# A change to a kernel

A Trainium2 kernel in raw Bass. Each change is traced through the code before it is run; then its result is given, and at the end why.

## The inputs

From the reference program:

~~~python
D_MODEL = 1024
BATCH = 1
SEQ = 256
DEPTH = 2
N_MEM = 256
EPS = 1e-6
ATTN_HEADS = 8
ATTN_KV_HEADS = 2
ATTN_REP = ATTN_HEADS // ATTN_KV_HEADS
ATTN_HEAD_DIM = 64
ATTN_WIDTH = ATTN_HEADS * ATTN_HEAD_DIM
ATTN_KV_WIDTH = ATTN_KV_HEADS * ATTN_HEAD_DIM
WINDOW = 128
ATTN_BLOCK = 128
S5_WIDTH = 512
S5_GROUP = 16
S5_GROUPS = S5_WIDTH // S5_GROUP
S5_STATE = 64
S5_DT_MIN = 0.001
S5_DT_MAX = 0.1
SSD_INNER = D_MODEL
SSD_HEAD_DIM = 64
SSD_HEADS = SSD_INNER // SSD_HEAD_DIM
SSD_GROUPS = 2
SSD_STATE = 64
SSD_CONV = 4
SSD_CHUNK = 128
SSD_CONV_DIM = SSD_INNER + 2 * SSD_GROUPS * SSD_STATE
N_BRANCH = 3
IN_COLS = ATTN_WIDTH + 2 * ATTN_KV_WIDTH + S5_WIDTH + SSD_INNER + SSD_CONV_DIM + SSD_HEADS + N_BRANCH * D_MODEL
XA_HEADS = 4
XA_HEAD_DIM = 64
XA_WIDTH = XA_HEADS * XA_HEAD_DIM
PEER_HEADS = 8
PEER_KEY_DIM = 256
PEER_N_KEYS = 128
PEER_N_EXPERTS = PEER_N_KEYS * PEER_N_KEYS
PEER_TOPK = 16
PEER_TOKEN_BLOCK = 128
~~~

The reference program's inputs, by name, type and shape:

~~~text
x: float32 [1, 256, 1024]
mem: float32 [1, 256, 1024]
norm_mix: float32 [2, 1024]
w_in: float32 [2, 1024, 6672]
attn_sinks: float32 [2, 8]
s5_lambda_re: float32 [2, 32, 64]
s5_lambda_im: float32 [2, 32, 64]
s5_log_dt: float32 [2, 32]
s5_b_re: float32 [2, 32, 64, 16]
s5_b_im: float32 [2, 32, 64, 16]
s5_c_re: float32 [2, 32, 16, 64]
s5_c_im: float32 [2, 32, 16, 64]
s5_d: float32 [2, 512]
s5_glu_a: float32 [2, 512, 1024]
s5_glu_b: float32 [2, 512, 1024]
ssd_conv_w: float32 [2, 4, 1280]
ssd_conv_b: float32 [2, 1280]
ssd_dt_bias: float32 [2, 16]
ssd_a_log: float32 [2, 16]
ssd_d: float32 [2, 16]
ssd_norm: float32 [2, 1024]
w_attn_out: float32 [2, 512, 1024]
w_ssd_out: float32 [2, 1024, 1024]
w_o: float32 [2, 1024, 1024]
norm_xattn: float32 [2, 1024]
norm_mem: float32 [2, 1024]
xa_wq: float32 [2, 1024, 256]
xa_wkv: float32 [2, 1024, 512]
xa_wo: float32 [2, 256, 1024]
norm_ffn: float32 [2, 1024]
peer_wq: float32 [2, 1024, 2048]
peer_k1: float32 [2, 128, 128]
peer_k2: float32 [2, 128, 128]
peer_u: float32 [2, 16384, 1024]
peer_v: float32 [2, 16384, 1024]
norm_final: float32 [1024]
~~~

## The kernel

This version passes the check below. Parts that the changes do not touch are left out, as marked.

~~~python
from contextlib import ExitStack
import math
import numpy as np
import concourse.bass as bass
from concourse import mybir
from concourse.alu_op_type import AluOpType as ALU
F32, F32R, U32, I32 = mybir.dt.float32, mybir.dt.float32r, mybir.dt.uint32, mybir.dt.int32
ACT = mybir.ActivationFunctionType
AX = mybir.AxisListType
P = 128
D = 1024
SEQ = 256
TT = SEQ // P
KT = D // P
HALF = 512
EPS = 1e-6
HEADS, KVH, REP, HD = 8, 2, 4, 64
# ... lines 18 to 20 left out
PH, TOPK, NKEYS = 8, 16, 128
EXPERTS = NKEYS * NKEYS
MAGIC = 12582912.0
TWO_PI = 6.283185
# ... lines 25 to 37 stand in the diff
_at = 0
for _name, _n in (("lr", 16), ("li", 16), ("ldt", 16), ("bre", 256), ("bim", 256), ("cre", 256), ("cim", 256),
                  ("s5d", 4), ("convw", 40), ("convb", 10), ("g_mix", 8), ("g_x", 8), ("g_mem", 8), ("g_ssd", 8),
# ... lines 41 to 52 left out
class Signal:
    def __init__(self, sem, per, pre=0):
        self.sem, self.per, self.pre = sem, per, pre
    def at(self, layer, k):
        return layer * self.per + (k + self.pre)
def build(nc, depth, x_d, mem_d, units_d, wq_d, par_d, const_d, gffn_d, gfin_d, table_d, memT_d, out_d):
    ctx = ExitStack()
    with ctx:
        def sb(name, shape, dt=F32):
            return ctx.enter_context(nc.sbuf_tensor(name, shape, dt))
        def sig(name, per, pre=0):
            return Signal(ctx.enter_context(nc.semaphore(name)), per, pre)
# ... lines 65 to 68 left out
        ring = sb("ring", [P, RING, UNIT])
        w_hi, w_lo = sb("w_hi", [P, RING, UNIT], F32R), sb("w_lo", [P, RING, UNIT], F32R)
        h_hi, h_lo = sb("h_hi", [P, KT, SEQ], F32R), sb("h_lo", [P, KT, SEQ], F32R)
        b_hi, b_lo = sb("b_hi", [P, KT, SEQ], F32R), sb("b_lo", [P, KT, SEQ], F32R)
# ... lines 73 to 75 left out
        zs = sb("zs", [P, TT, D])
        uT = sb("uT", [P, 4, SEQ])
        gnat = uT[:, :, :].rearrange("p a b -> p (a b)")
        kvx = sb("kvx", [P, 2 * HALF])
# ... lines 80 to 82 left out
        def pr(name):
            return par[:, COLS[name][0]:COLS[name][1]]
        def cut(t, start, *shape):
            n = int(np.prod(shape))
            v = t[:, start:start + n]
            if len(shape) == 2:
                v = v.rearrange("p (a b) -> p a b", b=shape[1])
            if len(shape) == 3:
                v = v.rearrange("p (a b c) -> p a b c", b=shape[1], c=shape[2])
            return v
# ... lines 93 to 97 left out
        qT, kT, vN = cut(arena, 4896, REP, SEQ), cut(arena, 5920, SEQ), cut(arena, 2048, TT, P)
        kxT, vx = cut(kvx, 0, 2, SEQ), cut(kvx, HALF, TT, SEQ)
        Zr, Zi, Cr, Ci = (cut(arena, 512 * i, S5TILES, 32) for i in range(4))
        Zflat = [cut(arena, 512 * i, 4 * P) for i in range(2)]
        xbcT, xbcC = cut(arena, 2304, 10, SEQ + 3), cut(arena, 13824, 10, SEQ)
        bb = cut(arena, 15136, 3, 256)
        S5N = 4 * SEQ
        rot_r, rot_i, tmp1, tmp2 = (cut(arena, 4896 + i * S5N, 4, SEQ) for i in range(4))
# ... lines 106 to 112 stand in the diff
        xdec, bN, s0 = cut(arena, 8192, D), cut(arena, 9216, P), cut(arena, 9344, HALF)
        cbm, ytmp = cut(arena, 9856, 4, P), cut(arena, 10368, D)
        sgate = cut(arena, 8192, 2, HALF)
        mergedT = cut(arena, 11392, KT, SEQ)
        memN = cut(arena, 0, TT, D)
# ... lines 118 to 123 stand in the diff
        sk, skw = cut(gates, 512, 2 * TT, NKEYS), cut(gates, 1024, 2 * TT, NKEYS)
# ... lines 125 to 131 stand in the diff
            _free[0] += n
            assert _free[0] <= 798
            return cut(small, _free[0] - n, *shape)
# ... lines 135 to 144 left out
        layer_base = tiny(1)
# ... lines 146 to 154 left out
        eid = sb("eid", [P, 16])
        idx_next = sb("idx_next", [P, TT, 16], U32)
# ... lines 157 to 162 stand in the diff
        gnat_in = sig("gnat_in", 16)
        unit_in = [sig(f"unit_in{r}", 16 * UNITS // RING) for r in range(RING)]
        wq_in = sig("wq_in", 16 * PH)
# ... lines 166 to 169 left out
        xT_full, hT_ready = sig("xT_full", 16, 4), sig("hT_ready", 16, 4)
        hi_ready, lo_ready, unit_used = sig("hi_ready", UNITS), sig("lo_ready", UNITS), sig("unit_used", UNITS)
        proj_free = [sig("proj_free0", 27), sig("proj_free1", 26)]
        score_full, score_read = sig("score_full", 4), sig("score_read", 1)
# ... lines 174 to 180 stand in the diff
        bb_ready, frames_ready = sig("bb_ready", 1), sig("frames_ready", 1)
        zT_full, zT_ready = sig("zT_full", 2), sig("zT_ready", 2)
# ... lines 183 to 199 left out
        wq_hi, wq_lo = sig("wq_hi", PH), sig("wq_lo", PH)
        qh_full, qh_ready = sig("qh_full", PH), sig("qh_ready", PH)
        sk_full, sk_ready = sig("sk_full", PH), sig("sk_ready", PH)
# ... lines 203 to 212 left out
        def _(sp):
            sp.dma_start(par[:, :], par_d[0]).then_inc(par_in.sem, 16)
            sp.dma_start(arena[:, 0:TT * D].rearrange("p (t d) -> p t d", t=TT),
                         mem_d.rearrange("b (t p) d -> p (b t) d", p=P)).then_inc(mem_in.sem, 16)
            sp.dma_start(x[:, :, :], x_d.rearrange("b (t p) d -> p (b t) d", p=P)).then_inc(x_in.sem, 16)
# ... lines 218 to 229 stand in the diff
                        unit_in[n % RING].sem, 16)
                    if n == U_SSD:
                        sp.wait_ge(xn_ready.sem, xn_ready.at(L, 4))
                        sp.dma_start(gnat, gffn_d[L].partition_broadcast(P)).then_inc(gnat_in.sem, 16)
                        sp.dma_start(wq, wq_d[L * PH].rearrange("p (k c) -> p k c", k=TT)).then_inc(wq_in.sem, 16)
                with sp.Fori(1, PH) as h:
# ... lines 236 to 241 stand in the diff
            sp.dma_start(gnat, gfin_d.partition_broadcast(P)).then_inc(gnat_in.sem, 16)
            sp.wait_ge(xn_ready.sem, xn_ready.at(depth, 2))
            sp.dma_start(out_d.rearrange("b (t p) d -> p (b t) d", p=P), xn[:, :, :]).then_inc(out_done.sem, 16)
            sp.wait_ge(out_done.sem, 16)
            for n in range(RING):
                sp.wait_ge(unit_in[n].sem, unit_in[n].per * depth + 16)
            sp.wait_ge(par_in.sem, 16 * (depth + 1))
        @block.gpsimd
        def _(pool):
# ... lines 251 to 262 left out
            def into_tiles(dst, src, scale):
                for g in range(2):
                    last = nc.gpsimd.tensor_scalar(
# ... lines 266 to 268 left out
            with pool.Fori(0, depth) as L:
                def weights_lo(n0, n1):
                    for n in range(n0, n1):
# ... lines 272 to 296 stand in the diff
        @block.tensor
        def _(pe):
            wq_h, wq_l = (t[:, 0:2, :].rearrange("p a b -> p (a b)") for t in (w_hi, w_lo))
            def product(out, a, b, start, stop):
                nc.tensor.matmul(out, a[0], b[0], start=start, stop=False)
                nc.tensor.matmul(out, a[0], b[1], start=False, stop=False)
                return nc.tensor.matmul(out, a[1], b[0], start=False, stop=stop)
            def transposes(xn_at, full):
                for tt in range(TT):
                    pe.wait_ge(xn_ready.sem, xn_at(tt + 1))
                    for half in range(2):
                        for i in range(4):
# ... lines 309 to 316 stand in the diff
                    for kt in range(KT):
                        q = slice(kt * SEQ + half * P, kt * SEQ + (half + 1) * P)
                        m = product(PJ[0][:, half * SEQ:(half + 1) * SEQ], (wq_h[:, q], wq_l[:, q]),
# ... lines 320 to 322 left out
                for tt in range(TT):
                    for half in range(2):
                        r = 2 * tt + half
# ... lines 326 to 332 stand in the diff
                        pe.wait_ge(diag_ready.sem, diag_ready.at(L, h * (TT * TOPK) + (n + 1)))
                        for half in range(2):
                            m = nc.tensor.matmul(M[2 * tt + half][:, :], diag[:, k % 4, :],
# ... lines 336 to 377 stand in the diff
                    columns_T(J_QKVUX + n, U_QKVUX + 2 * n, hT)
# ... lines 379 to 386 stand in the diff
                        m = nc.tensor.matmul(M[G][:, j * P:(j + 1) * P], qT[g, j, 0:P], kT[g, 0:P], start=True, stop=True)
# ... lines 388 to 425 left out
                for n in range(6, 8):
                    columns_T(J_QKVUX + n, U_QKVUX + 2 * n, hT)
                s5_outputs(0)
                s5_inputs(2)
# ... lines 430 to 448 stand in the diff
                for G in range(KVH):
# ... lines 450 to 453 left out
                pe.wait_ge(wdt_ready.sem, wdt_ready.at(L, 1))
# ... lines 455 to 588 left out
                transposes(lambda k: xn_ready.at(L, 6 + k), xT_full)
                pe.wait_ge(hT_ready.sem, hT_ready.at(L, 16))
                peer_scores(L, 0)
# ... lines 592 to 598 stand in the diff
            def norm_root(need, done):
                act.wait_ge(ms_ready.sem, need)
                A(root, ms, ACT.Sqrt).then_inc(root_ready.sem, 1)
            def sin_cos(frac, s, c, hs, sign):
# ... lines 603 to 608 left out
                return A(c, hs, ACT.Copy, scale=-2.0, bias=1.0)
# ... lines 610 to 619 stand in the diff
                        if n >= RING:
                            act.wait_ge(unit_used.sem, unit_used.at(L, n - RING + 1))
                        A(w_hi[:, n % RING, :], ring[:, n % RING, :], ACT.Copy).then_inc(hi_ready.sem, 1)
                        made[0] = n + 1
                def evac(j, out, func=ACT.Copy, **kw):
                    weights_hi(UNITS_OF_JOB[j] + 3)
                    act.wait_ge(unit_used.sem, unit_used.at(L, UNITS_OF_JOB[j]))
                    n = out.shape
# ... lines 628 to 634 stand in the diff
                    act.drain()
# ... lines 636 to 638 left out
                    A(turn, phi, ACT.Copy, bias=MAGIC).then_inc(phi_ready.sem, 1)
                def trig(c):
                    act.wait_ge(frac_ready.sem, frac_ready.at(L, c + 1))
                    if c >= 2:
                        act.wait_ge(state_ready.sem, state_ready.at(L, c - 1))
# ... lines 644 to 659 stand in the diff
                trig(1)
                turns(2)
                for tt in range(TT):
                    act.wait_ge(max_ready.sem, max_ready.at(L, tt + 1))
                    s = (sc0, sc1)[tt]
# ... lines 665 to 679 stand in the diff
                A(b_hi[:, 4:8, :], uT[:, :, :], ACT.Gelu_apprx_tanh)
                act.drain()
                A(uT[:, :, :], uT[:, :, :], ACT.Gelu_apprx_tanh).then_inc(ys5_gelu.sem, 1)
                evac(J_Z + 2, zs[:, 0, HALF:D], ACT.Silu)
                evac(J_Z + 3, zs[:, 1, HALF:D], ACT.Silu)
                for G in range(2):
                    act.wait_ge(pT_full.sem, pT_full.at(L, G + 1))
                    A(pT0[:, G * HALF:(G + 1) * HALF], M[2 + G][:, :], ACT.Copy).then_inc(pT_ready.sem, 1)
                act.wait_ge(dt_arg.sem, dt_arg.at(L, 1))
                A(sp_e, sp_a, ACT.Exp, scale=-1.0)
                A(nega, pr("alog"), ACT.Exp).then_inc(dt_exp.sem, 1)
                act.wait_ge(dt_one.sem, dt_one.at(L, 1))
                A(sp_l, sp_d, ACT.Ln).then_inc(dt_log.sem, 1)
                for q in range(4):
                    act.wait_ge(pT_full.sem, pT_full.at(L, 3 + q))
                    A(pT1[:, q // 2, (q % 2) * HALF:(q % 2 + 1) * HALF], M[q][:, :], ACT.Copy).then_inc(pT_ready.sem, 1)
# ... lines 696 to 701 left out
                for c in range(2):
                    for half in range(2):
                        act.wait_ge(xs_full.sem, xs_full.at(L, 2 * c + half + 1))
                        A(xsn[:, c, half * HALF:(half + 1) * HALF], M[2 * c + half][:, :], ACT.Copy).then_inc(xs_ready.sem, 1)
# ... lines 706 to 740 left out
                for tt in range(TT):
                    act.wait_ge(mxx_ready.sem, mxx_ready.at(L, tt + 1))
                    for h in range(XH):
                        A(scx[:, tt, h, :], M[2 * tt + h // 2][:, (h % 2) * SEQ:(h % 2 + 1) * SEQ], ACT.Exp,
                          scale=HD ** -0.5, bias=mxx[:, tt, h:h + 1], accum_out=sumx[:, tt, h:h + 1])
                    A(small[:, 799:800], small[:, 799:800], ACT.Copy).then_inc(expx_ready.sem, 1)
                    act.drain()
                for tt in range(TT):
                    for kb in range(TT):
                        act.wait_ge(pTx_full.sem, pTx_full.at(L, 2 * tt + kb + 1))
                        A(pTx[:, tt, :, :].rearrange("p h k -> p (h k)")[:, kb * HALF:(kb + 1) * HALF],
                          M[(4, 0)[tt] + kb][:, :], ACT.Copy).then_inc(pTx_ready.sem, 1)
                assert made[0] == UNITS
                def peer_hi(h):
                    act.wait_ge(wq_in.sem, wq_in.at(L, h * 16 + 16))
                    A(w_hi[:, 0:2, :], wq, ACT.Copy).then_inc(wq_hi.sem, 1)
                def peer_out(h):
                    act.wait_ge(qh_full.sem, qh_full.at(L, h + 1))
                    A(qh, PJ[0][:, :].rearrange("p (a t) -> p a t", a=2), ACT.Copy).then_inc(qh_ready.sem, 1)
                    act.wait_ge(sk_full.sem, sk_full.at(L, h + 1))
                    A(sk, PJ[1][:, :].rearrange("p (r k) -> p r k", r=4), ACT.Copy).then_inc(sk_ready.sem, 1)
                def peer_exp(h, tt):
                    act.wait_ge(top_ready.sem, top_ready.at(L, h * TT + (tt + 1)))
# ... lines 764 to 769 stand in the diff
                        act.wait_ge(dot_ready.sem, dot_ready.at(L, h * (TT * TOPK) + (n + 1)))
# ... lines 771 to 776 left out
                        A(diag[:, k % 4, :], ident, ACT.Copy, scale=act_w[:, k:k + 1]).then_inc(diag_ready.sem, 1)
                        if k == 12 and more:
# ... lines 779 to 784 stand in the diff
                    peer_out(h + 1)
# ... lines 786 to 789 left out
                act.wait_ge(unit_used.sem, unit_used.at(L, U_XO))
# ... lines 791 to 804 left out
        def _(dve):
            V = nc.vector
            TS, TTn, STT = V.tensor_scalar, V.tensor_tensor, V.scalar_tensor_tensor
            def bc(ap, axis, shape):
                return ap.unsqueeze(axis).to_broadcast(shape)
            def norm_sums(src):
# ... lines 811 to 814 left out
                TS(ms, ssq, 1.0 / D, EPS, ALU.mult, ALU.add).then_inc(ms_ready.sem, 1)
            def norm_rows(src, root_at, gain=None):
# ... lines 817 to 819 left out
                for tt in range(TT):
                    if gain is None:
                        TS(xn[:, tt, :], src[:, tt, :], rstd[:, tt:tt + 1], None, ALU.mult).then_inc(xn_ready.sem, 1)
# ... lines 823 to 825 left out
            def norm(src, root_at, gain=None):
                norm_sums(src)
                norm_rows(src, root_at, gain)
            def cut_in_two(hi, lo, v):
# ... lines 830 to 850 stand in the diff
                dve.drain()
                TS(e_n, e_n, MAGIC, -126.0, ALU.subtract, ALU.max)
# ... lines 853 to 861 left out
                for c in (1 / 720, 1 / 120, 1 / 24, 1 / 6, 0.5, 1.0):
                    dve.drain()
                    STT(e_p, e_p, c, e_f, ALU.add, ALU.mult)
# ... lines 865 to 870 stand in the diff
                TTn(th, pr("li"), dts5, ALU.mult)
                dve.drain()
                TS(th2pi, th, 1.0 / (2 * math.pi), None, ALU.mult)
                dve.drain()
                TS(t16a, th2pi, MAGIC, MAGIC, ALU.add, ALU.subtract)
                dve.drain()
                TTn(ang, th2pi, t16a, ALU.subtract).then_inc(s5_arg.sem, 1)
                exp_exact(mag, la)
# ... lines 879 to 894 stand in the diff
                for half in range(2):
# ... lines 896 to 948 left out
            def publish(L, h, tt):
# ... lines 950 to 953 left out
                V.tensor_copy(idx[:, tt, :], idx_next[:, tt, :]).then_inc(idx_ready.sem, 1)
                dve.drain()
            def query_rest(L, h):
                dve.wait_ge(wq_hi.sem, wq_hi.at(L, h + 1))
                TTn(w_lo[:, 0:TT, :], wq, w_hi[:, 0:TT, :].bitcast(F32), ALU.subtract).then_inc(wq_lo.sem, 1)
            def peer_head(L, h, more, convert):
                for tt in range(TT):
                    for k in range(TOPK):
# ... lines 962 to 968 left out
                        if more and k == 3:
                            if tt == 0:
                                dve.wait_ge(sk_ready.sem, sk_ready.at(L, h + 2))
# ... lines 972 to 978 left out
                            query_rest(L, h + 2)
# ... lines 980 to 985 stand in the diff
                        i = TTn(x[:, tt, c], x[:, tt, c], M[2 * tt + half][:, :], ALU.add)
# ... lines 987 to 989 left out
            with dve.Fori(0, depth) as L:
# ... lines 991 to 993 left out
                def fractions(c):
                    dve.wait_ge(phi_ready.sem, phi_ready.at(L, c + 1))
                    STT(turn, turn, MAGIC, phi, ALU.subtract, ALU.subtract).then_inc(frac_ready.sem, 1)
# ... lines 997 to 1034 left out
                TTn(wdt_lo[:, :], pr("wdt"), wdt_hi[:, :].bitcast(F32), ALU.subtract).then_inc(wdt_ready.sem, 1)
# ... lines 1036 to 1052 left out
                dve.drain()
                for tt in range(TT):
# ... lines 1055 to 1065 stand in the diff
                        ys5_pre.sem, 1)
                for c in range(4):
# ... lines 1068 to 1094 left out
                    if c == 0:
                        for tt in range(TT):
# ... lines 1097 to 1101 left out
                            s = (sc0, sc1)[tt]
                            TTn(s, s, bc(sums[:, tt, :], 2, [P, HEADS, P * (tt + 1)]), ALU.mult).then_inc(p_ready.sem, 1)
# ... lines 1104 to 1111 stand in the diff
                    for c in range(10):
                        src = xbcT[:, c, k:k + SEQ]
# ... lines 1114 to 1122 left out
                def attention_out(tt):
                    dve.wait_ge(o_full.sem, o_full.at(L, tt + 1))
                    ts = slice(tt * P, (tt + 1) * P)
# ... lines 1126 to 1128 left out
                TTn(b_lo[:, 4:8, :], uT[:, :, :], b_hi[:, 4:8, :].bitcast(F32), ALU.subtract).then_inc(ys5_ready.sem, 1)
# ... lines 1130 to 1218 left out
                for i in range(4):
# ... lines 1220 to 1227 left out
                    last = cut_in_two(b_hi[:, 2 * i:2 * i + 2, :], b_lo[:, 2 * i:2 * i + 2, :], m)
# ... lines 1229 to 1252 left out
                for tt in range(TT):
                    dve.wait_ge(ox_full.sem, ox_full.at(L, tt + 1))
                    ts = slice(tt * P, (tt + 1) * P)
# ... lines 1256 to 1299 left out
def lay_out(a, depth):
    f = lambda n: np.asarray(a[n])[:depth]
    w_in = f("w_in")
    L = depth
    def tiles(w):
        l, k, n = w.shape
        return w.reshape(l, k // P, P, n // P, P).transpose(0, 3, 2, 1, 4)
    def by_tiles(w, per):
        t = tiles(w)
        l, n, p, k, c = t.shape
        return t.reshape(l, n // per, per, p, k * c).transpose(0, 1, 3, 2, 4).reshape(l, n // per, P, UNIT)
    def by_rows(w, kts, cols):
        l, k, n = w.shape
        t = w.reshape(l, k // (kts * P), kts, P, n // cols, cols).transpose(0, 4, 1, 3, 2, 5)
        return t.reshape(l, -1, P, UNIT)
    q = w_in[:, :, 0:512].reshape(L, D, KVH, REP, HD).transpose(0, 1, 3, 2, 4).reshape(L, D, 512)
    k, v = w_in[:, :, 512:640], w_in[:, :, 640:768]
    u, z, xbc = w_in[:, :, 768:1280], w_in[:, :, 1280:2304], w_in[:, :, 2304:3584]
    wdt, gat = w_in[:, :, 3584:3600], w_in[:, :, 3600:6672]
    wao = f("w_attn_out").reshape(L, KVH, REP, HD, D).transpose(0, 2, 1, 3, 4).reshape(L, 512, D)
# ... lines 1320 to 1326 stand in the diff
    assert units.shape[1] == UNITS
    units = np.concatenate([units.reshape(L * UNITS, P, UNIT), np.zeros((RING, P, UNIT), np.float32)])
# ... lines 1329 to 1358 left out
def program(nc, arrays, depth):
    aps = [nc.dram_tensor(f"in_{n}", v.shape, F32, kind="ExternalInput").ap() for n, v in arrays.items()]
    out = nc.dram_tensor("out", (1, SEQ, D), F32, kind="ExternalOutput").ap()
    memT_d = nc.dram_tensor("memT_scratch", (P, KT * SEQ), F32, kind="Internal").ap()
# ... lines 1363 to 1372 left out
~~~

## The check

Each version is built for the chip and then run in the instruction-level simulator with its race detector on. The run must end, and the outputs must be finite and agree with the reference within bounds. A version can fail by a data race, a semaphore race, a deadlock, NaN or inf, wrong values, a read of memory that it has not written, or a refusal by the build. The simulator fills memory that was never written with NaN and refuses most reads of bytes that still belong to an earlier tile.

## Change 1, to the kernel above

~~~diff
--- before.py
+++ after.py
@@ -25,13 +25,13 @@
 FAR = 1e30
 UNIT = 1024
 RING = 4
-U_QKVUX, U_XK, U_XV, U_Z, U_GAB, U_ATTN, U_GC, U_GLU, U_SSD, U_WO, U_XQ, U_XO = (
-    0, 20, 22, 24, 32, 48, 52, 60, 68, 76, 84, 86)
+U_XK, U_XV, U_QKVUX, U_Z, U_GAB, U_ATTN, U_GC, U_GLU, U_SSD, U_WO, U_XQ, U_XO = (
+    0, 2, 4, 24, 32, 48, 52, 60, 68, 76, 84, 86)
 UNITS = 88
-J_QKVUX, J_XK, J_XV, J_Z, J_GAB, J_ATTN, J_GC, J_GLU, J_SSD, J_WO, J_XQ, J_XO = (
-    0, 10, 11, 12, 16, 24, 28, 32, 40, 44, 48, 49)
+J_XK, J_XV, J_QKVUX, J_Z, J_GAB, J_ATTN, J_GC, J_GLU, J_SSD, J_WO, J_XQ, J_XO = (
+    0, 1, 2, 12, 16, 24, 28, 32, 40, 44, 48, 49)
 JOBS = 53
-UNITS_OF_JOB = ([2 * n + 2 for n in range(10)] + [22, 24] + [28, 28, 32, 32] + [34 + 2 * n for n in range(8)]
+UNITS_OF_JOB = ([2, 4] + [2 * n + 6 for n in range(10)] + [28, 28, 32, 32] + [34 + 2 * n for n in range(8)]
                 + [49, 50, 51, 52] + [54, 56, 58, 60] + [61 + n for n in range(8)] + [70, 72, 74, 76]
                 + [80, 80, 84, 84] + [86] + [87, 87, 88, 88])
 COLS = {}
@@ -106,7 +106,6 @@
         sn, cs = [cut(arena, 8992 + i * S5N, 4, SEQ) for i in (0, 2)], [cut(arena, 8992 + i * S5N, 4, SEQ) for i in (1, 3)]
         phi, turn = cut(arena, 13088, 4, SEQ), cut(arena, 14112, 4, SEQ)
         xflat = xn[:, :, :].rearrange("p a b -> p (a b)")
-        memT = cut(xflat, 0, KT, SEQ)
         xr_, xi_ = cut(xflat, 0, 4, SEQ), cut(xflat, S5N, 4, SEQ)
         xsn, xdt = cut(arena, 0, TT, D), cut(arena, 2048, TT, D)
         adU, decayE = cut(arena, 4096, SSDH, P), cut(arena, 6144, SSDH, P)
@@ -118,6 +117,7 @@
         memT0 = cut(arena, 2048, KT, SEQ)
         qxT = cut(arena, 0, 2, SEQ)
         scx, pTx = cut(arena, 1024, TT, XH, SEQ), cut(arena, 3072, TT, XH, TT * P)
+        memT = cut(zs[:, :, :].rearrange("p a b -> p (a b)"), 0, KT, SEQ)
         wq = zs[:, :, :].rearrange("p a b -> p (a b)").rearrange("p (k c) -> p k c", k=TT)
         rows = arena[:, :].rearrange("p (s r) -> p s r", s=SLOTS)
         qh = cut(gates, 0, 2, SEQ)
@@ -125,7 +125,6 @@
         cand, candw = cut(gates, 1536, TT, 256), cut(gates, 2048, TT, 256)
         onehot, picked = cut(gates, 2560, 2, 256), cut(gates, 3072, 2, 256)
         diag = cut(gates, 3584, 4, P)
-        junk = cut(kvx, 0, D)
         _free = [0]
         def tiny(*shape):
             n = int(np.prod(shape))
@@ -157,6 +156,7 @@
         idx = sb("idx", [P, TT, 16], U32)
         psum = ctx.enter_context(nc.psum_tensor("psum", [P, 8, HALF], F32))
         PJ, M = [psum[:, i, :] for i in range(2)], [psum[:, i, :] for i in range(2, 8)]
+        junk = psum[:, 6:8, :].rearrange("p a b -> p (a b)")
         const_in = sig("const_in", 0, 0)
         x_in, mem_in = sig("x_in", 0), sig("mem_in", 0)
         par_in = sig("par_in", 16)
@@ -174,7 +174,7 @@
         max_ready, exp_ready, p_ready = sig("max_ready", 2), sig("exp_ready", 2), sig("p_ready", 2)
         pT_full, pT_ready = sig("pT_full", 6), sig("pT_ready", 6)
         o_full, oT_ready = sig("o_full", 2), sig("oT_ready", 2)
-        memT_in, hm_ready, wdt_ready = sig("memT_in", 16), sig("hm_ready", 1), sig("wdt_ready", 1)
+        memT_in, hm_ready, wdt_ready = sig("memT_in", 16), sig("hm_ready", 1, 1), sig("wdt_ready", 1)
         wdt_rounded = sig("wdt_rounded", 1)
         memT_made, memT_out = sig("memT_made", 0), sig("memT_out", 0)
         s5_arg, s5_trig = sig("s5_arg", 1, 1), sig("s5_trig", 1, 1)
@@ -218,12 +218,9 @@
             sp.dma_start(const[:, :], const_d).then_inc(const_in.sem, 16)
             for n in range(RING):
                 sp.dma_start(ring[:, n, :], units_d[n]).then_inc(unit_in[n].sem, 16)
-            sp.wait_ge(memT_made.sem, 1)
+            sp.wait_ge(memT_made.sem, 4)
             sp.dma_start(memT_d.rearrange("p (k t) -> p k t", k=KT), memT0).then_inc(memT_out.sem, 16)
-            sp.wait_ge(memT_out.sem, 16)
             with sp.Fori(0, depth) as L:
-                sp.wait_ge(hT_ready.sem, hT_ready.at(L, 4))
-                sp.dma_start(memT, memT_d.rearrange("p (k t) -> p k t", k=KT)).then_inc(memT_in.sem, 16)
                 for n in range(UNITS):
                     sp.wait_ge(lo_ready.sem, lo_ready.at(L, n + 1))
                     sp.dma_start(ring[:, n % RING, :], units_d[L * UNITS + (n + RING)]).then_inc(
@@ -236,6 +233,9 @@
                     sp.wait_ge(wq_lo.sem, wq_lo.at(L, h))
                     sp.dma_start(wq, wq_d[L * PH + h].rearrange("p (k c) -> p k c", k=TT)).then_inc(
                         wq_in.sem, 16)
+                sp.wait_ge(wq_lo.sem, wq_lo.at(L, PH))
+                sp.wait_ge(memT_out.sem, 16)
+                sp.dma_start(memT, memT_d.rearrange("p (k t) -> p k t", k=KT)).then_inc(memT_in.sem, 16)
                 sp.wait_ge(sk_full.sem, sk_full.at(L, PH))
                 sp.dma_start(par[:, :], par_d[L + 1]).then_inc(par_in.sem, 16)
             sp.wait_ge(hn_ready.sem, depth)
@@ -272,25 +272,25 @@
                         pool.wait_ge(hi_ready.sem, hi_ready.at(L, n + 1))
                         nc.gpsimd.tensor_tensor(w_lo[:, n % RING, :], ring[:, n % RING, :],
                                                 w_hi[:, n % RING, :].bitcast(F32), ALU.subtract).then_inc(lo_ready.sem, 1)
-                weights_lo(0, 2)
+                weights_lo(4, 6)
                 pool.wait_ge(par_in.sem, par_in.at(L, 16))
                 pool.wait_ge(hT_ready.sem, hT_ready.at(L, 4))
                 nc.gpsimd.sem_inc(gather_go.sem, 1)
                 nc.gpsimd.memset(arena[:, 0:2048], 0.0)
                 pool.drain()
-                weights_lo(2, 6)
+                weights_lo(6, 9)
                 pool.drain()
                 into_tiles(Cr, pr("cre"), 1.0)
                 into_tiles(Ci, pr("cim"), -1.0)
                 pool.drain()
-                weights_lo(6, 8)
+                weights_lo(9, 11)
                 pool.wait_ge(bb_ready.sem, bb_ready.at(L, 1))
                 nc.gpsimd.sem_inc(gather_go.sem, 1)
                 pool.drain()
                 into_tiles(Zr, bb[:, 0, :], 1.0)
                 into_tiles(Zi, bb[:, 1, :], 1.0).then_inc(frames_ready.sem, 1)
                 pool.drain()
-                weights_lo(8, UNITS)
+                weights_lo(11, UNITS)
                 gathers(L, 0, True)
                 with pool.Fori(1, PH) as h:
                     gathers(L, h, False)
@@ -309,8 +309,60 @@
                             c = (4 * half + i) * P
                             t = nc.tensor.transpose(M[2 * tt + half][:, i * P:(i + 1) * P], xn[:, tt, c:c + P], ident)
                         t.then_inc(full.sem, 1)
+            def at(s, k):
+                return s.at(0, k)
+            def unit(n):
+                pe.wait_ge(lo_ready.sem, at(lo_ready, n + 1))
+                return w_hi[:, n % RING, :], w_lo[:, n % RING, :]
+            def job(j):
+                if j >= 2:
+                    pe.wait_ge(proj_free[j % 2].sem, at(proj_free[j % 2], j // 2))
+                return PJ[j % 2]
+            def both(t, *at):
+                return tuple(v[at] for v in t)
+            hT, bT = (h_hi, h_lo), (b_hi, b_lo)
+            ALLP = slice(None)
+            def tile_T(out, w, i, kts, src, k0=0):
+                for kt in range(kts):
+                    q = (i * kts + kt) * P
+                    m = product(out, both(w, ALLP, slice(q, q + P)), both(src, ALLP, k0 + kt, ALLP),
+                                kt == 0, kt == kts - 1)
+                return m
+            def columns_T(j, n, src):
+                out = job(j)
+                for i in range(2):
+                    tile_T(out[:, i * SEQ:(i + 1) * SEQ], unit(n + i), 0, KT, src).then_inc(unit_used.sem, 1)
+            def narrow_T(j, n, k0):
+                out, w = job(j), unit(n)
+                for i in range(2):
+                    m = tile_T(out[:, i * SEQ:(i + 1) * SEQ], w, i, 4, bT, k0)
+                m.then_inc(unit_used.sem, 1)
+            def rows_N(banks, n, units, kts, cols, src):
+                for v in range(units):
+                    w = unit(n + v)
+                    for tt in range(TT):
+                        for k in range(kts):
+                            m = product(banks[tt], both(src, ALLP, kts * v + k, slice(tt * P, (tt + 1) * P)),
+                                        both(w, ALLP, slice(k * cols, (k + 1) * cols)),
+                                        v == 0 and k == 0, v == units - 1 and k == kts - 1)
+                    m.then_inc(unit_used.sem, 1)
+            def memory_keys():
+                pe.wait_ge(hm_ready.sem, at(hm_ready, 0))
+                columns_T(J_XK, U_XK, bT)
+            def memory_values():
+                out, halves = job(J_XV), (unit(U_XV), unit(U_XV + 1))
+                for tt in range(TT):
+                    for kt in range(KT):
+                        k = (kt % 4) * SEQ
+                        m = product(out[:, tt * SEQ:(tt + 1) * SEQ], both(bT, ALLP, kt, slice(tt * P, (tt + 1) * P)),
+                                    both(halves[kt // 4], ALLP, slice(k, k + SEQ)), kt == 0, kt == KT - 1)
+                        if tt == TT - 1 and kt % 4 == 3:
+                            m.then_inc(unit_used.sem, 1)
             pe.wait_ge(const_in.sem, 16)
             transposes(lambda k: k, xT_full)
+            memory_keys()
+            memory_values()
+            pe.wait_ge(memT_made.sem, 4)
             def peer_scores(L, h):
                 pe.wait_ge(wq_lo.sem, wq_lo.at(L, h + 1))
                 for half in range(2):
@@ -326,7 +378,7 @@
                         m = nc.tensor.matmul(PJ[1][:, r * NKEYS:(r + 1) * NKEYS], qh[:, half, tt * P:(tt + 1) * P],
                                              pr(("k1", "k2")[half]), start=True, stop=True)
                 m.then_inc(sk_full.sem, 1)
-            def peer_mix(L, h):
+            def peer_mix(L, h, last=False):
                 for tt in range(TT):
                     for k in range(TOPK):
                         n = tt * TOPK + k
@@ -336,42 +388,13 @@
                                                  rows[:, k % SLOTS, D + half * HALF:D + (half + 1) * HALF],
                                                  start=(k == 0), stop=(k == TOPK - 1))
                         m.then_inc(row_used.sem, 1)
+                        if last and n == 13:
+                            memory_keys()
+                        if last and n == 20:
+                            pe.wait_ge(sk_ready.sem, sk_ready.at(L, PH))
+                            memory_values()
             with pe.Fori(0, depth) as L:
-                def unit(n):
-                    pe.wait_ge(lo_ready.sem, lo_ready.at(L, n + 1))
-                    return w_hi[:, n % RING, :], w_lo[:, n % RING, :]
-                def job(j):
-                    if j >= 2:
-                        pe.wait_ge(proj_free[j % 2].sem, proj_free[j % 2].at(L, j // 2))
-                    return PJ[j % 2]
-                def both(t, *at):
-                    return tuple(v[at] for v in t)
-                hT, bT = (h_hi, h_lo), (b_hi, b_lo)
-                ALLP = slice(None)
-                def tile_T(out, w, i, kts, src, k0=0):
-                    for kt in range(kts):
-                        q = (i * kts + kt) * P
-                        m = product(out, both(w, ALLP, slice(q, q + P)), both(src, ALLP, k0 + kt, ALLP),
-                                    kt == 0, kt == kts - 1)
-                    return m
-                def columns_T(j, n, src):
-                    out = job(j)
-                    for i in range(2):
-                        tile_T(out[:, i * SEQ:(i + 1) * SEQ], unit(n + i), 0, KT, src).then_inc(unit_used.sem, 1)
-                def narrow_T(j, n, k0):
-                    out, w = job(j), unit(n)
-                    for i in range(2):
-                        m = tile_T(out[:, i * SEQ:(i + 1) * SEQ], w, i, 4, bT, k0)
-                    m.then_inc(unit_used.sem, 1)
-                def rows_N(banks, n, units, kts, cols, src):
-                    for v in range(units):
-                        w = unit(n + v)
-                        for tt in range(TT):
-                            for k in range(kts):
-                                m = product(banks[tt], both(src, ALLP, kts * v + k, slice(tt * P, (tt + 1) * P)),
-                                            both(w, ALLP, slice(k * cols, (k + 1) * cols)),
-                                            v == 0 and k == 0, v == units - 1 and k == kts - 1)
-                        m.then_inc(unit_used.sem, 1)
+                at = lambda s, k: s.at(L, k)
                 transposes(lambda k: xn_ready.at(L, k), xT_full)
                 pe.wait_ge(hT_ready.sem, hT_ready.at(L, 4))
                 for n in range(2):
@@ -379,8 +402,8 @@
                 out = job(J_QKVUX + 2)
                 tile_T(out[:, 0:SEQ], unit(U_QKVUX + 4), 0, KT, hT).then_inc(unit_used.sem, 1)
                 rows_N([out[:, SEQ + tt * P:SEQ + (tt + 1) * P] for tt in range(TT)], U_QKVUX + 5, 1, KT, P, hT)
-                pe.wait_ge(proj_free[0].sem, proj_free[0].at(L, 2))
-                pe.wait_ge(proj_free[1].sem, proj_free[1].at(L, 1))
+                pe.wait_ge(proj_free[0].sem, proj_free[0].at(L, 3))
+                pe.wait_ge(proj_free[1].sem, proj_free[1].at(L, 2))
                 for G in range(KVH):
                     g = slice(64 * G, 64 * G + 64)
                     for j in range(REP):
@@ -430,19 +453,9 @@
                 for n in range(8, 10):
                     columns_T(J_QKVUX + n, U_QKVUX + 2 * n, hT)
                 s5_outputs(1)
-                pe.wait_ge(hm_ready.sem, hm_ready.at(L, 1))
-                columns_T(J_XK, U_XK, bT)
                 s5_inputs(3)
-                out, halves = job(J_XV), (unit(U_XV), unit(U_XV + 1))
-                for tt in range(TT):
-                    for kt in range(KT):
-                        k = (kt % 4) * SEQ
-                        m = product(out[:, tt * SEQ:(tt + 1) * SEQ], both(bT, ALLP, kt, slice(tt * P, (tt + 1) * P)),
-                                    both(halves[kt // 4], ALLP, slice(k, k + SEQ)), kt == 0, kt == KT - 1)
-                        if tt == TT - 1 and kt % 4 == 3:
-                            m.then_inc(unit_used.sem, 1)
+                rows_N([job(J_Z), job(J_Z + 1)], U_Z, 4, 2, HALF, hT)
                 s5_outputs(2)
-                rows_N([job(J_Z), job(J_Z + 1)], U_Z, 4, 2, HALF, hT)
                 s5_outputs(3)
                 rows_N([job(J_Z + 2), job(J_Z + 3)], U_Z + 4, 4, 2, HALF, hT)
                 pe.wait_ge(p_ready.sem, p_ready.at(L, 1))
@@ -592,7 +605,8 @@
                 with pe.Fori(0, PH - 1) as h:
                     peer_scores(L, h + 1)
                     peer_mix(L, h)
-                peer_mix(L, PH - 1)
+                at = lambda s, k: s.at(L, s.per + k)
+                peer_mix(L, PH - 1, last=True)
         @block.scalar
         def _(act):
             A = nc.scalar.activation
@@ -610,10 +624,26 @@
             def s5_angles(need):
                 act.wait_ge(s5_arg.sem, need)
                 sin_cos(ang, sn16, cs16, hs16, 1.0).then_inc(s5_trig.sem, 1)
+            def memory_hi(n, at):
+                act.wait_ge(unit_in[n].sem, at(unit_in[n], 16))
+                A(w_hi[:, n, :], ring[:, n, :], ACT.Copy).then_inc(hi_ready.sem, 1)
+            def memory_out(j, at):
+                act.wait_ge(unit_used.sem, at(unit_used, UNITS_OF_JOB[j]))
+                A((kxT, vx)[j], PJ[j][:, :].rearrange("p (a b) -> p a b", a=2), ACT.Copy).then_inc(proj_free[j].sem, 1)
+            norm_root(1, 1)
+            for tt in range(TT):
+                for half in range(2):
+                    act.wait_ge(xT_full.sem, 2 * tt + half + 1)
+                    A(memT0[:, 4 * half:4 * half + 4, tt * P:(tt + 1) * P], M[2 * tt + half][:, :].rearrange(
+                        "p (i t) -> p i t", i=4), ACT.Copy).then_inc(memT_made.sem, 1)
             s5_angles(1)
-            norm_root(1, 1)
+            for n in range(RING):
+                memory_hi(n, lambda s, k: s.at(0, k))
+            for j in (J_XK, J_XV):
+                memory_out(j, lambda s, k: s.at(0, k))
+            act.wait_ge(memT_out.sem, 16)
             with act.Fori(0, depth) as L:
-                made = [0]
+                made = [RING]
                 def weights_hi(upto):
                     for n in range(made[0], min(upto, UNITS)):
                         act.wait_ge(unit_in[n % RING].sem, unit_in[n % RING].at(L, 16 * (n // RING + 1)))
@@ -628,7 +658,7 @@
                     src = PJ[j % 2][:, :] if len(n) == 2 else PJ[j % 2][:, :].rearrange("p (a b) -> p a b", a=n[1])
                     A(out, src, func, **kw).then_inc(proj_free[j % 2].sem, 1)
                 act.wait_ge(par_in.sem, par_in.at(L, 16))
-                weights_hi(RING)
+                weights_hi(2 * RING)
                 norm_root(ms_ready.at(L, 1), 1)
                 A(wdt_hi[:, :], pr("wdt"), ACT.Copy).then_inc(wdt_rounded.sem, 1)
                 def turns(c):
@@ -644,16 +674,16 @@
                     sin_cos(turn, sn[c % 2], cs[c % 2], turn, -1.0).then_inc(trig_ready.sem, 1)
                 turns(0)
                 trig(0)
-                evac(0, qT[:, 0:2, :], scale=HD ** -0.5)
-                evac(1, qT[:, 2:4, :], scale=HD ** -0.5)
-                weights_hi(UNITS_OF_JOB[2] + 3)
-                act.wait_ge(unit_used.sem, unit_used.at(L, UNITS_OF_JOB[2]))
+                evac(J_QKVUX + 0, qT[:, 0:2, :], scale=HD ** -0.5)
+                evac(J_QKVUX + 1, qT[:, 2:4, :], scale=HD ** -0.5)
+                weights_hi(UNITS_OF_JOB[J_QKVUX + 2] + 3)
+                act.wait_ge(unit_used.sem, unit_used.at(L, UNITS_OF_JOB[J_QKVUX + 2]))
                 A(kT, PJ[0][:, 0:SEQ], ACT.Copy)
                 A(vN, PJ[0][:, SEQ:2 * SEQ].rearrange("p (a b) -> p a b", a=TT), ACT.Copy).then_inc(
                     proj_free[0].sem, 1)
                 turns(1)
-                evac(3, uT[:, 0:2, :])
-                evac(4, uT[:, 2:4, :])
+                evac(J_QKVUX + 3, uT[:, 0:2, :])
+                evac(J_QKVUX + 4, uT[:, 2:4, :])
                 for part in range(2):
                     act.wait_ge(zT_full.sem, zT_full.at(L, part + 1))
                     A(Zflat[part], M[part][:, :], ACT.Copy).then_inc(zT_ready.sem, 1)
@@ -665,15 +695,13 @@
                     for h in range(HEADS):
                         A(s[:, h, :], s[:, h, :], ACT.Exp, bias=nmx[:, tt, h:h + 1], accum_out=sums[:, tt, h:h + 1])
                     A(esink[:, tt, :], sinkd[:, tt, :], ACT.Exp).then_inc(exp_ready.sem, 1)
-                    evac(5 + tt, xbcT[:, 2 * tt:2 * tt + 2, 3:3 + SEQ])
-                evac(7, xbcT[:, 4:6, 3:3 + SEQ])
+                    evac(J_QKVUX + 5 + tt, xbcT[:, 2 * tt:2 * tt + 2, 3:3 + SEQ])
+                evac(J_QKVUX + 7, xbcT[:, 4:6, 3:3 + SEQ])
                 trig(2)
                 turns(3)
-                evac(8, xbcT[:, 6:8, 3:3 + SEQ])
-                evac(9, xbcT[:, 8:10, 3:3 + SEQ])
+                evac(J_QKVUX + 8, xbcT[:, 6:8, 3:3 + SEQ])
+                evac(J_QKVUX + 9, xbcT[:, 8:10, 3:3 + SEQ])
                 trig(3)
-                evac(J_XK, kxT)
-                evac(J_XV, vx)
                 evac(J_Z, zs[:, 0, 0:HALF], ACT.Silu)
                 evac(J_Z + 1, zs[:, 1, 0:HALF], ACT.Silu)
                 act.wait_ge(ys5_pre.sem, ys5_pre.at(L, 4))
@@ -764,6 +792,7 @@
                     A(gnext[:, tt, :], gnext[:, tt, :], ACT.Exp, accum_out=psum16[:, tt:tt + 1])
                     A(small[:, 799:800], small[:, 799:800], ACT.Copy).then_inc(topexp_ready.sem, 1)
                     act.drain()
+                at_next = lambda s, k: s.at(L, s.per + k)
                 def peer_weights(h, tt, more, convert):
                     for k in range(TOPK):
                         n = tt * TOPK + k
@@ -779,6 +808,12 @@
                             peer_exp(h + 1, tt)
                         if k == 10 and convert and tt == 0:
                             peer_hi(h + 2)
+                        if not more and n in range(RING):
+                            memory_hi(n, at_next)
+                        if not more and n == 18:
+                            memory_out(J_XK, at_next)
+                        if not more and n == 26:
+                            memory_out(J_XV, at_next)
                     if not more and tt == 0:
                         s5_angles(s5_arg.at(L, 1))
                 def peer_of(h, convert):
@@ -830,21 +865,21 @@
                 V.tensor_copy(hi, v)
                 dve.drain()
                 return TTn(lo, v, hi.bitcast(F32), ALU.subtract)
-            def norm_T(full_at, gain, tiles=range(TT)):
+            def norm_T(full_at, gain, tiles=range(TT), hi=h_hi, lo=h_lo):
                 for tt in tiles:
                     for half in range(2):
                         dve.wait_ge(xT_full.sem, full_at(2 * tt + half + 1))
                         ks, ts = slice(4 * half, 4 * half + 4), slice(tt * P, (tt + 1) * P)
                         src = M[2 * tt + half][:, :].rearrange("p (i t) -> p i t", i=4)
                         if gain is None:
-                            i = cut_in_two(h_hi[:, ks, ts], h_lo[:, ks, ts], src)
+                            i = cut_in_two(hi[:, ks, ts], lo[:, ks, ts], src)
                         else:
-                            TTn(h_hi[:, ks, ts], src, bc(gain[:, ks], 2, [P, 4, P]), ALU.mult)
+                            TTn(hi[:, ks, ts], src, bc(gain[:, ks], 2, [P, 4, P]), ALU.mult)
                             dve.drain()
                             for k in range(4):
                                 kt = 4 * half + k
-                                i = STT(h_lo[:, kt, ts], src[:, k, :], gain[:, kt:kt + 1],
-                                        h_hi[:, kt, ts].bitcast(F32), ALU.mult, ALU.subtract)
+                                i = STT(lo[:, kt, ts], src[:, k, :], gain[:, kt:kt + 1],
+                                        hi[:, kt, ts].bitcast(F32), ALU.mult, ALU.subtract)
                         i.then_inc(hT_ready.sem, 1)
             def exp_exact(out, z):
                 TS(e_n, z, 1.4426950408889634, MAGIC, ALU.mult, ALU.add)
@@ -865,6 +900,9 @@
                 dve.drain()
                 STT(out, e_p, 1.0, e_i[:, :].bitcast(F32), ALU.add, ALU.mult)
                 dve.drain()
+            def memory_lo(n, at):
+                dve.wait_ge(hi_ready.sem, at(hi_ready, n + 1))
+                TTn(w_lo[:, n, :], ring[:, n, :], w_hi[:, n, :].bitcast(F32), ALU.subtract).then_inc(lo_ready.sem, 1)
             def s5_small():
                 exp_exact(dts5, pr("ldt"))
                 TTn(la, pr("lr"), dts5, ALU.mult)
@@ -879,16 +917,14 @@
             V.memset(layer_base, 0.0)
             V.memset(small[:, 798:800], 0.0)
             dve.wait_ge(par_in.sem, 16)
-            s5_small()
             dve.wait_ge(mem_in.sem, 16)
             norm(memN, 1)
-            for tt in range(TT):
-                for half in range(2):
-                    dve.wait_ge(xT_full.sem, 2 * tt + half + 1)
-                    V.tensor_copy(memT0[:, 4 * half:4 * half + 4, tt * P:(tt + 1) * P], M[2 * tt + half][:, :].rearrange(
-                        "p (i t) -> p i t", i=4)).then_inc(hT_ready.sem, 1)
+            norm_T(lambda k: k, pr("g_mem"), hi=b_hi, lo=b_lo)
             dve.drain()
-            V.tensor_copy(eid[:, 3:4], layer_base).then_inc(memT_made.sem, 1)
+            V.tensor_copy(eid[:, 3:4], layer_base).then_inc(hm_ready.sem, 1)
+            s5_small()
+            for n in range(RING):
+                memory_lo(n, lambda s, k: s.at(0, k))
             dve.wait_ge(const_in.sem, 16)
             dve.wait_ge(x_in.sem, 16)
             def routing_halves(h, tt):
@@ -980,6 +1016,17 @@
                         if not more and tt == 0 and k == 3:
                             dve.wait_ge(par_in.sem, par_in.at(L, 32))
                             s5_small()
+                        if not more and tt == 0 and k in range(5, 9):
+                            memory_lo(k - 5, lambda s, i: s.at(L, s.per + i))
+                        if not more and tt == 0 and k == 9:
+                            dve.wait_ge(memT_in.sem, memT_in.at(L, 16))
+                            TTn(memT, memT, bc(pr("g_mem"), 2, [P, KT, SEQ]), ALU.mult)
+                            dve.drain()
+                        if not more and tt == 0 and k == 10:
+                            V.tensor_copy(b_hi[:, :, :], memT)
+                            dve.drain()
+                        if not more and tt == 0 and k == 11:
+                            TTn(b_lo[:, :, :], memT, b_hi[:, :, :].bitcast(F32), ALU.subtract).then_inc(hm_ready.sem, 1)
                     for half in range(2):
                         c = slice(half * HALF, (half + 1) * HALF)
                         dve.wait_ge(row_used.sem, row_used.at(L, h * (TT * TOPK) + (tt + 1) * TOPK))
@@ -1055,11 +1102,6 @@
                     TTn(sinkd[:, tt, :], pr("sinks"), mx[:, tt, :], ALU.subtract)
                     TS(nmx[:, tt, :], mx[:, tt, :], -1.0, None, ALU.mult).then_inc(max_ready.sem, 1)
                 fractions(1)
-                dve.wait_ge(memT_in.sem, memT_in.at(L, 16))
-                TTn(memT, memT, bc(pr("g_mem"), 2, [P, KT, SEQ]), ALU.mult)
-                dve.drain()
-                cut_in_two(b_hi[:, :, :], b_lo[:, :, :], memT).then_inc(hm_ready.sem, 1)
-                dve.drain()
                 def s5_out(c):
                     dve.wait_ge(y_full.sem, y_full.at(L, c + 1))
                     STT(uT[:, c, :], uT[:, c, :], pr("s5d")[:, c:c + 1], M[4 + c % 2][:, 0:SEQ], ALU.mult, ALU.add).then_inc(
@@ -1104,8 +1146,8 @@
                     dve.drain()
                 V.memset(xbcT[:, :, 0:3], 0.0)
                 cw = pr("convw").rearrange("p (c k) -> p c k", k=4)
-                dve.wait_ge(proj_free[1].sem, proj_free[1].at(L, 5))
-                dve.wait_ge(proj_free[0].sem, proj_free[0].at(L, 5))
+                dve.wait_ge(proj_free[1].sem, proj_free[1].at(L, 6))
+                dve.wait_ge(proj_free[0].sem, proj_free[0].at(L, 6))
                 V.tensor_copy(eid[:, 1:2], layer_base)
                 dve.drain()
                 for k in range(4):
@@ -1320,7 +1362,7 @@
     wkv = f("xa_wkv")
     glu = np.stack([by_tiles(f("s5_glu_b"), 2), by_tiles(f("s5_glu_a"), 2)], 2).reshape(L, -1, P, UNIT)
     units = np.concatenate([
-        by_tiles(np.concatenate([q, k, v, u, xbc], 2), 1), by_tiles(wkv[:, :, :256], 1), by_rows(wkv[:, :, 256:], 4, 256),
+        by_tiles(wkv[:, :, :256], 1), by_rows(wkv[:, :, 256:], 4, 256), by_tiles(np.concatenate([q, k, v, u, xbc], 2), 1),
         by_rows(z, 2, 512), by_tiles(gat[:, :, :2 * D], 1), by_tiles(wao, 2), by_tiles(gat[:, :, 2 * D:], 1), glu,
         by_tiles(f("w_ssd_out"), 1), by_rows(f("w_o"), 2, 512), by_tiles(f("xa_wq"), 1), by_rows(f("xa_wo"), 2, 512),
     ], 1)
~~~

### Trace

1. Hunks in order.
- Constants: XK and XV become units 0-3 and jobs 0-1; QKVUX becomes units 4-23 and jobs 2-11.
- `memT` moves from `xn` to `zs`, the bytes of `wq`. `junk` moves from `kvx` to PSUM indices 6-7, which are M[4] and M[5].
- `hm_ready` gets pre=1. `memT_made` is counted to 4.
- SP: the memT reload moves to the layer's end, after `wq_lo`.
- Pool: ranges become 4-6, 6-9, 9-11, 11-88.
- PE: helpers are hoisted with a rebindable `at`; memory products run in a prelude and in the last head.
- ACT: takes over the memT0 copies, and gains `memory_hi`, `memory_out` and `made = [RING]`.
- DVE: `norm_T` gets hi/lo targets; `memory_lo` and the memT work enter the last head; proj_free waits rise to 6.
- Host: wkv units are laid first.

2. Layout. XK has 2 tiles, XV 2 row units, then 20 QKVUX units: 0, 2, 4, 24. `UNITS_OF_JOB` starts 2, 4, 6, ..., 24, then 28. Job 4 uses units 8 and 9, and its entry is 10. The host concatenation has the same order.

3. proj_free counts. Even jobs 0, 2, 4 have been evacuated at value 3, and odd jobs 1, 3 at value 2. Those are the new waits before the scores, and they cover qT, kT and vN. For xbcT, odd jobs 1..11 and even jobs 0..10 give 6 and 6. Job 2 in layer L waits `at(L, 1)`, met by `memory_out(J_XK)` from the prelude or from layer L-1. Totals remain 27 and 26 per layer.

4. `at` binding. In the prelude `at(hm_ready, 0)` is 1, met by the `eid[:, 3:4]` copy. In layer L's last head it is L + 1 + 0 + 1 = L+2: one prelude increment plus L+1 layer increments. `at(lo_ready, 1)` there is 88(L+1)+1. Python calls `memory_keys` after the rebind, so the closure takes the new function. `*at` inside `both` is a parameter of its own.

5. Can increments from two engines be confused on `lo_ready`? DVE makes 1-4, Pool makes 5 and on. Pool's unit 4 needs `hi_ready` 5. ACT reaches that only after `memory_out(J_XV)`, which waits `unit_used` 4, and PE had waited lo 4 for that. The same chain holds in a later layer through the n == 26 call. The next DVE increments follow PE's use of all 88 units. No mixed meeting exists.

6. w_hi slots 0-1 hold head 7's query weights. Does `memory_hi(0)` overwrite them early? `peer_out(7)` on ACT waited `qh_full.at(L, 8)` before the last head, after PE's product. `memory_lo(0)` follows hi_ready, so it is behind that too. Slots 2-3 last held units 86 and 87, consumed before the final transposes. The ring has next-layer units 0-3: `unit_in` per is 352, and `at_next(unit_in[n], 16)` is 352(L+1)+16, the count after 1+22(L+1) loads. In the last layer these are the host's zero units.

7. Last head, first trips. ACT at n=0..3 issues `memory_hi`; DVE at k=5..8 waits for them, with dots 1-4 already issued. At k=9 DVE waits `memT_in` 16(L+1). SP issues that after `wq_lo.at(L, 8)` and `memT_out` 16, both already due by then. PE after n=13 waits `hm_ready`, raised at k=11, and DVE needs nothing from row 13 to reach k=11. ACT at n=18 waits two units issued by PE after row 13; at n=26 it waits four, the last two issued after row 20. Those rows' diagonals are already made. No cycle appears.

8. Par. At k=9 the gain must be layer L+1's. The k=3 branch waits `par_in.at(L, 32)`, and SP's reload waits for the last key scores. The gain is right in both prelude and loop.

9. zs. The memT DMA follows the last read of `wq` by DVE (`wq_lo`) and by ACT (which precedes it). After DVE's in-place multiply of `memT` at k=9, the next `zs` writer is `evac(J_Z)`, behind PE jobs that follow `hm_ready`. b_hi and b_lo: their last readers were the output projections, whose results DVE had already added. New values are read in `memory_values`, whose completion ACT observes before later layer work.

10. kvx. `memory_out` writes it during the last head. The cross-attention readers are finished, and `junk` no longer uses it. The old junk aliased kxT and could only be used in the peer phase. Dots now write M[4:6] from DVE; fp32 PSUM output is legal there. PE mixes into M[0]-M[3], and memory products use PJ. The dot lines themselves are left out, so their operand forms are not visible.

11. PJ. Keys go to PJ[0]; `peer_scores` waited for the qh copy in left-out lines, as qh is needed for the scores. Values go to PJ[1] after `sk_ready.at(L, PH)`. M keeps separate banks, so the open mix groups keep their has_written bits.

12. Prelude. ACT does root, memT0, angles, hi, out. DVE does norm, norm_T, s5_small, lo. PE does transposes, keys, values, then `memT_made` 4 before rewriting M. Each wait has an earlier producer. ACT waits `memT_out` 16 before vN lands at arena 2048; Pool's clear stops at 2048. `hT_ready` still receives four, so pre=4 holds, and Pool's clear of memN stands behind 8.

13. Do ACT and DVE meet in one PSUM bank? ACT waits `xT_full` >= 2*tt+half+1 and reads M[2*tt+half]; `norm_T` on DVE waits the same value and reads the same bank. Nothing orders the two reads. The Trainium skill's PSUM page says such reads collide on silicon, reads against reads included. No byte is written by either, so a detector of conflicting accesses has no write to report; whether this one counts two reads of a bank is not shown. The place stays open.

14. Pool ranges. `weights_lo(6, 9)` needs hi 9, made at the first QKVUX evacuation, `weights_hi(9)`, with `unit_used` 5. `weights_lo(9, 11)` needs hi 11, made at job 4's step (10+3) or at job 3's (8+3). PE has units up to 10 before `bb_ready`, enough for q, k, v and the scores.

15. Weighing. Counts, aliases and wait cycles close. The one exposed place is step 13, the simultaneous ACT and DVE reads of M[0]-M[3] in the prelude, which would be a B if read pairs count. The riskiest new write, memT over `wq`, is closed by `sp.wait_ge(wq_lo.sem, wq_lo.at(L, PH))`. The forecast is a pass, with B as the main alternative.

Verdict before the run: it passes the check (chance of passing: 66 in 100).

### Result

The version failed with a data race.

~~~text
PsumBankConflict: PSUM bank conflict (core 0): Activation READ(psum) and the earlier DVE READ(psum) both use PSUM bank 2, partitions 0-31, and nothing orders them: the earlier instruction is DVE instruction #11 and engine Activation is only synchronized with DVE instructions through #9.
Prior Instruction I-7033 : DVE TensorTensor wait:S[xT_full]>=1 out=[dt.float32r@b_hi_set:[[2048, 128], [256, 4], [1, 128]]] in=[dt.float32@psum_set+1024:[[4096, 128], [1, 512]], dt.float32@par_set+1142:[[1598, 128], [1, 4], [0, 128]]] op=AluOpType.mult 
Current Instruction I-5157 : ACT Activation wait:S[xT_full]>=1 out=[dt.float32@arena_set+2048:[[16384, 128], [256, 4], [1, 128]]] in=[dt.float32@psum_set+1024:[[4096, 128], [1, 512]], 0, 1, 0] func=ActivationFunctionType.Copy  update:S[memT_made]++1
~~~

## Trying a fix

Step 13 found this. Bank 2 is M[0]: DVE #11 is the first multiply of `norm_T`, and Activation I-5157 the first `memT0` copy; both wait only `xT_full` >= 1. The copies must follow DVE's last read of each bank, which `hT_ready` already marks, for M[1] to M[3] too.

~~~diff
--- before.py
+++ after.py
@@ -634,5 +634,5 @@
             for tt in range(TT):
                 for half in range(2):
-                    act.wait_ge(xT_full.sem, 2 * tt + half + 1)
+                    act.wait_ge(hT_ready.sem, 2 * tt + half + 1)
                     A(memT0[:, 4 * half:4 * half + 4, tt * P:(tt + 1) * P], M[2 * tt + half][:, :].rearrange(
                         "p (i t) -> p i t", i=4), ACT.Copy).then_inc(memT_made.sem, 1)
~~~

The last `STT` of each half raises `hT_ready` after DVE has finished with its bank, so all four copies follow those reads and, through DVE, the transposes. `norm_T` never waits for `memT_made`, so no cycle forms. No count changes, and layer 0's increments come after PE's wait for `memT_made` 4. The remaining risk is a second fault hidden by this early stop, chiefly the new `junk` in PSUM or the last head's left-out lines. Chance of passing: 76 in 100.

The patched version passed the check.

The run confirms that the conflict is gone and that no second fault stops the check; the patched version was not run on a chip. The patch cures the fault by ordering the two readers of each bank. "The copies must follow DVE's last read" is too strong: the opposite order, with `norm_T` waiting for `memT_made` per half, would also order the reads.

## Why change 1 failed

The rule that decides is in the message and in the Trainium skill's PSUM page: two engines may not use one bank and quadrant unordered, and two reads count. Before the change DVE alone read these banks in the prelude, for its own memT0 copy.

By the Trainium skill's PSUM page, overlapping ScalarE and VectorE reads raise `PSUM_COLLISION` and mostly return wrong data, so a chip would be exposed too (not run).

The trace in hindsight. Step 13 found the exact pair and established that nothing orders the reads. It then set against this that a detector of conflicting accesses would have no write to report, although the PSUM rule it had just cited counts reads against reads. Leaving the place open was the error; the printed lines closed it as a fault.

Step 15 carried that error on, setting a known unordered pair below a pass.

Step 14 is loose: hi 11 is already made at job 3, since 8 + 3 is 11, so job 4 is not needed. The numbers of steps 3, 4 and 6, such as the proj_free counts, `hm_ready` L+2 and 352 per layer, hold. The trace named no second fault, and the run of the patched version showed none.

To carry over. When a change moves one of two reads of a PSUM bank to another engine, check that a semaphore orders the two readers against each other and not only each against the producer; on one bank and quadrant, two reads are already a conflict.
